# A change to a kernel

A Trainium2 kernel in Tile. Each change is traced through the code before it is run; then its result is given, and at the end why.

## The inputs

From the reference program:

~~~python
D_MODEL = 1024
BATCH = 1
SEQ = 2048
DEPTH = 1
DEC_BATCH = 8
DEC_SEQ = 4
PAST_LEN = 2048
PAGE_SIZE = 128
ATT_HEAD_DIM = 64
ATT_HEADS = (D_MODEL // 2) // ATT_HEAD_DIM
ATT_KV_HEADS = ATT_HEADS // 4
ATT_GROUP = ATT_HEADS // ATT_KV_HEADS
ATT_WIDTH = ATT_HEADS * ATT_HEAD_DIM
WINDOW = 128
NUM_BUCKETS = 32
MAX_DISTANCE = 128
HG_KEY = 128
HG_VAL = 128
HG_HEADS = (D_MODEL // 2) // HG_VAL
HG_WIDTH = HG_HEADS * HG_VAL
HG_FDIM = HG_HEADS * HG_KEY
HG_CHUNK = 64
MIX_WIDTH = ATT_WIDTH + HG_WIDTH
D_FF = ((8 * D_MODEL // 3 + 127) // 128) * 128
CONV_W = 3
RMS_EPS = 1e-6
SPLITS = (ATT_WIDTH, ATT_KV_HEADS * ATT_HEAD_DIM, ATT_KV_HEADS * ATT_HEAD_DIM,
          HG_FDIM, HG_FDIM, HG_WIDTH, HG_WIDTH)
PROJ_WIDTH = sum(SPLITS)
SPLIT_IDX = [sum(SPLITS[:i + 1]) for i in range(len(SPLITS) - 1)]
kernel_name = 'hymba_swa_sink_hgrn2_convffn_step'
_first_inputs = setup_inputs
_narrow_inputs = setup_inputs
~~~

The reference program's inputs, by name, type and shape:

~~~text
x_prompt: float32 [1, 2048, 1024]
x_sample: float32 [8, 4, 1024]
cache_k_win: float32 [1, 8, 128, 2, 64]
cache_v_win: float32 [1, 8, 128, 2, 64]
state_hgrn: float32 [1, 8, 4, 128, 128]
state_conv: float32 [1, 8, 2, 2816]
norm1_g: float32 [1, 1024]
w_in: float32 [1, 1024, 2816]
attn_sinks: float32 [1, 8]
rel_bias: float32 [32, 8]
lb_gamma: float32 [2, 512]
attn_out_g: float32 [1, 512]
hg_out_g: float32 [1, 512]
w_out: float32 [1, 1024, 1024]
norm2_g: float32 [1, 1024]
w_ffn_in: float32 [1, 1024, 5632]
conv_w: float32 [1, 3, 2816]
conv_b: float32 [1, 2816]
w_ffn_out: float32 [1, 2816, 1024]
final_g: float32 [1024]
~~~

## The kernel

This version passes the check below. Parts that the changes do not touch are left out, as marked.

~~~python
from contextlib import ExitStack
import numpy as np
import concourse.bass as bass
import concourse.tile as tile
from concourse import mybir
from concourse._compat import with_exitstack
F32 = mybir.dt.float32
F32R = mybir.dt.float32r
I32 = mybir.dt.int32
AF = mybir.ActivationFunctionType
ALU = mybir.AluOpType
AX = mybir.AxisListType
P = 128
SEQ = 2048
NS = 32
KT = 8
NH = 4
DFF = 2816
NFF = DFF // P
EPS = 1e-6
NEG = -1.0e30
LEVELS = (64, 32, 16, 8, 4, 2)
GROUPS = (2,) * 11
XTRA = 544
TQ = [512, 512, 512, 544]
BLK = [[(0, 512)]] * 3 + [[(0, 272), (272, 272)]]
V_N1, V_N2, V_NF, V_AG, V_HG, V_LB, V_CW, V_CB, V_SK, V_SR = 0, 8, 16, 24, 28, 32, 40, 106, 128, 136
V_N = 137
C_ID, C_SCAN, C_M1 = 0, 128, 672
C_N = 688
@with_exitstack
def hybrid_step(ctx, tc, ins, outs):
# ... lines 33 to 35 left out
    cst = ctx.enter_context(tc.tile_pool(name="cst", bufs=1))
    wp = ctx.enter_context(tc.tile_pool(name="wp", bufs=2))
    xp = ctx.enter_context(tc.tile_pool(name="xp", bufs=1))
    sp = ctx.enter_context(tc.tile_pool(name="sp", bufs=1))
    pg = ctx.enter_context(tc.tile_pool(name="pg", bufs=1, space=bass.MemoryType.PSUM))
    pm = ctx.enter_context(tc.tile_pool(name="pm", bufs=1, space=bass.MemoryType.PSUM))
    dp = ctx.enter_context(tc.tile_pool(name="dp", bufs=1, space=bass.MemoryType.DRAM))
    NX, NA, NB, NL, NG, NM = 49, 8, 6, 4, 3, 5
    def xx(shape, name, dt=F32):
        return xp.tile(shape, dt, tag="xx", name=name, bufs=NX)
    def ta(shape, name, dt=F32):
        return xp.tile(shape, dt, tag="ta", name=name, bufs=NA)
    def tb(shape, name, dt=F32):
        return xp.tile(shape, dt, tag="tb", name=name, bufs=NB)
    def ld(shape, name, dt=F32):
        return xp.tile(shape, dt, tag="ld", name=name, bufs=NL)
    def gbank(shape, name):
        return pg.tile(shape, F32, tag="g", name=name, bufs=NG)
    def mbank(shape, name):
        return pm.tile(shape, F32, tag="m", name=name, bufs=NM)
    def small(shape, name, bufs=4):
        return sp.tile(shape, F32, tag="s_" + name, name=name, bufs=bufs)
    def hilo(src, hi, lo):
        act(hi, src, AF.Copy)
        dve.tensor_tensor(out=lo, in0=src, in1=hi.bitcast(F32), op=ALU.subtract)
    wcount = [0]
    def weight(src, n=1024):
        i = wcount[0]
        wcount[0] += 1
        raw = wp.tile([P, 1024], F32, tag="raw", name=f"wr{i}", bufs=2)
        hi = wp.tile([P, 1024], F32R, tag="hl", name=f"wh{i}", bufs=6)
        lo = wp.tile([P, 1024], F32R, tag="hl", name=f"wl{i}", bufs=6)
        nc.sync.dma_start(raw[:, :n], src)
        hilo(raw[:, :n], hi[:, :n], lo[:, :n])
        return hi, lo
    def gemm(out, terms):
        n = 3 * len(terms)
        i = 0
        for wh, wl, xh, xl in terms:
            for a, b in ((wh, xh), (wh, xl), (wl, xh)):
                nc.tensor.matmul(out, lhsT=a, rhs=b, start=(i == 0), stop=(i == n - 1))
                i += 1
    vec = cst.tile([P, V_N], F32, tag="vec", name="vec")
    nc.sync.dma_start(vec, ins["vec"])
    con = cst.tile([P, C_N], F32, tag="con", name="con")
    nc.sync.dma_start(con, ins["con"])
    ident = con[:, C_ID:C_ID + P]
    reset = con[:, C_SCAN:C_SCAN + XTRA]
    ones = cst.tile([P, P], F32, tag="ones", name="ones")
    nc.gpsimd.memset(ones, 1.0)
    epsc = cst.tile([P, 1], F32, tag="epsc", name="epsc")
    nc.gpsimd.memset(epsc, EPS)
    def pieces(q, w=512):
        return [(0, 512)] + ([(512, NS)] if q == 3 else []) if w == 512 else BLK[q]
    def rms_rstd(acc, q, dim, name, pcs=None):
        r = xx([P, TQ[q]], f"rs_{name}")
        for o, n in (BLK[q] if pcs is None else pcs):
            ps = mbank([P, n], f"ss_{name}")
            nc.tensor.matmul(ps, lhsT=ones, rhs=acc[:, o:o + n], start=True, stop=True)
            act(r[:, o:o + n], ps, AF.Ln, scale=1.0 / dim, bias=epsc)
            act(r[:, o:o + n], r[:, o:o + n], AF.Exp, scale=-0.5)
        return r
    def norm_hilo(q, get, n, goff, dim, name):
        acc = xx([P, TQ[q]], f"acc_{name}")
        act(acc, get(0), AF.Square)
        for k in range(1, n):
            t = tb([P, TQ[q]], f"sq_{name}")
            act(t, get(k), AF.Square)
            dve.tensor_tensor(out=acc, in0=acc, in1=t, op=ALU.add)
        r = rms_rstd(acc, q, dim, name)
        his, los = [], []
        for k in range(n):
            h = ta([P, TQ[q]], f"h_{name}")
            dve.scalar_tensor_tensor(out=h, in0=get(k), scalar=vec[:, goff + k:goff + k + 1], in1=r,
                                     op0=ALU.mult, op1=ALU.mult)
            hi = xx([P, TQ[q]], f"hi_{name}{k}", F32R)
            lo = xx([P, TQ[q]], f"lo_{name}{k}", F32R)
            hilo(h, hi, lo)
            his.append(hi)
            los.append(lo)
        return his, los
    def norm1(q):
        def load(k, alloc=ld):
            t = alloc([P, TQ[q]], f"xr{q}_{k}")
            nc.sync.dma_start(t, ins[f"x{q}"][:, k, :])
            return t
        get = load
        if q == 0:
            raw = [load(k, xx) for k in range(KT)]
            get = raw.__getitem__
        return norm_hilo(q, get, KT, V_N1, 1024, f"n1{q}")
    xn = {0: norm1(0)}
    lmask = cst.tile([P, 64 * 7 + P], I32, tag="lmask", name="lmask")
# ... lines 129 to 135 left out
    scr = dp.tile([8, 384], F32, tag="scr", name="scr")
# ... lines 137 to 141 left out
    bias = []
    for h2 in range(4):
# ... lines 144 to 150 left out
        bt = cst.tile([P, 2, 256], F32, tag=f"bias{h2}", name=f"bias{h2}")
        dve.tensor_copy(bt, bps)
        bias.append(bt)
    def bias_sample():
        bias_s = xx([P, 2, 160], "bias_s")
        sel = [ld([4, 4, P], "sel") for _ in range(2)]
        for z in range(2):
            nc.sync.dma_start(sel[z], ins["sel"][:, 4 * z:4 * z + 4, :])
        sps = mbank([P, 132], "sps")
        for h in range(8):
            nc.tensor.matmul(sps, lhsT=sel[h // 4][:, h % 4, :], rhs=bias[h // 2][0:4, h % 2, 0:132],
                             start=(h == 0), stop=(h == 7))
        for z in range(2):
            act(bias_s[:, z, 0:P], sps[:, 0:P], AF.Copy)
        bnew = xx([P, 4], "bnew")
        dve.tensor_copy(bnew, sps[:, P:132])
        bneg = xx([P, 16], "bneg")
        m1 = con[:, C_M1:C_M1 + 16]
        dve.tensor_scalar(out=bneg, in0=m1, scalar1=-NEG, scalar2=NEG, op0=ALU.mult, op1=ALU.add)
        btmp = xx([P, 16, 4], "btmp")
        dve.tensor_tensor(out=btmp, in0=m1.unsqueeze(2).to_broadcast([P, 16, 4]),
                          in1=bnew.unsqueeze(1).to_broadcast([P, 16, 4]), op=ALU.mult)
        dve.tensor_tensor(out=bias_s[:, :, P:160].rearrange("p z (b t) -> p z b t", t=4),
                          in0=btmp.rearrange("p (z b) t -> p z b t", z=2),
                          in1=bneg.rearrange("p (z b) -> p z b", z=2).unsqueeze(3).to_broadcast([P, 2, 8, 4]), op=ALU.add)
        return bias_s
    lbt = cst.tile([P, 3, NH], F32, tag="lbt", name="lbt")
# ... lines 178 to 192 left out
    ctail = cst.tile([P, NFF, 2], F32, tag="ctail", name="ctail")
    nc.gpsimd.memset(ctail, 0.0)
    cst_s = cst.tile([P, NFF, 8, 2], F32, tag="cst_s", name="cst_s")
    nc.sync.dma_start(cst_s, ins["conv_s"])
    kprev = [None]
    vprev = [None]
    state = [None] * NH
    def attention(q):
        T = TQ[q]
        xh, xl = xn[q]
        kh = xx([P, T], f"kh{q}", F32R)
        kl = xx([P, T], f"kl{q}", F32R)
        vt = xx([P, T], f"vt{q}")
        kraw = xx([P, P + NS], f"kraw{q}") if q == 3 else None
        qsm = xx([P, 4, NS], f"qsm{q}") if q == 3 else None
        qh = [xx([P, T], f"qh{q}{c}", F32R) for c in range(4)]
        ql = [xx([P, T], f"ql{q}{c}", F32R) for c in range(4)]
        for u in range(6):
            wh, wl = weight(ins["w_in"][u])
            wh = wh.rearrange("p (k f) -> p k f", f=P)
            wl = wl.rearrange("p (k f) -> p k f", f=P)
            for o, n in BLK[q]:
                ps = gbank([P, n], "ga")
                gemm(ps, [(wh[:, k, :], wl[:, k, :], xh[k][:, o:o + n], xl[k][:, o:o + n]) for k in range(KT)])
                last = o + n - NS
                if u == 0:
                    hi, lo = kh[:, o:o + n], kl[:, o:o + n]
                    act(hi, ps, AF.Copy)
                    dve.tensor_tensor(out=lo, in0=ps, in1=hi.bitcast(F32), op=ALU.subtract)
                    if q == 3 and o > 0:
                        dve.tensor_copy(kraw, ps[:, n - NS - P:n])
                elif u == 1:
                    act(vt[:, o:o + n], ps, AF.Copy)
                else:
                    c = u - 2
                    hi, lo = qh[c][:, o:o + n], ql[c][:, o:o + n]
                    act(hi, ps, AF.Copy, scale=0.125)
                    dve.scalar_tensor_tensor(out=lo, in0=ps, scalar=0.125, in1=hi.bitcast(F32),
                                             op0=ALU.mult, op1=ALU.subtract)
                    if q == 3 and o > 0:
                        act(qsm[:, c, :], ps[:, n - NS:n], AF.Copy, scale=0.125)
        oat = [xx([P, T], f"oat{q}{c}") for c in range(4)]
        kj = kprev[0]
        if kj is not None:
            for t, s in zip(kj, (kh, kl)):
# ... lines 238 to 240 left out
            nc.tensor.transpose(vtp[:, j, :], vt[:, j * P:(j + 1) * P], ident)
        blocks = []
        for j in range(4):
            v = xx([P, 8, 64], "vpad", F32R)
            dve.memset(v.bitcast(F32), 0.0)
            src = vtp[:, j, :].rearrange("p (a d) -> p a d", a=2)
            act(v[:, 0:4:3, :], src, AF.Copy)
            dve.tensor_tensor(out=v[:, 4:8:3, :], in0=src, in1=v[:, 0:4:3, :].bitcast(F32), op=ALU.subtract)
            blocks.append(v)
        for j in range(4):
# ... lines 251 to 255 left out
                kc = (kh[:, (j - 1) * P:(j + 1) * P], kl[:, (j - 1) * P:(j + 1) * P])
            vb = [vprev[0] if j == 0 else blocks[j - 1], blocks[j]] if has else [blocks[j]]
            qc = slice(j * P, (j + 1) * P)
            ops = mbank([P, 4, P], "ops")
            for kv in range(2):
                r = slice(64 * kv, 64 * kv + 64)
                mx = small([P, 4], "mx")
                pt = []
                for hp in range(2):
                    sps_ = mbank([P, 2, nk], "sps")
                    for c2 in range(2):
                        c = 2 * hp + c2
                        for i, (a, b) in enumerate(((qh, kc[0]), (qh, kc[1]), (ql, kc[0]))):
                            nc.tensor.matmul(sps_[:, c2, :], lhsT=a[c][r, qc], rhs=b[r, :],
                                             start=(i == 0), stop=(i == 2))
                    p_ = ta([P, 2, nk], "pp")
                    h0 = 4 * kv + 2 * hp
# ... lines 273 to 302 left out
                        nc.tensor.matmul(ops.rearrange("p a d -> p (a d)"), lhsT=a, rhs=b.rearrange("p a d -> p (a d)"),
                                         start=(kv == 0 and kb == 0 and i == 0),
                                         stop=(kv == 1 and kb == nk // P - 1 and i == 2))
            for c in range(4):
                act(oat[c][:, qc], ops[:, c, :], AF.Copy)
        if q < 3:
            kprev[0] = tuple(sp.tile([P, 256], F32R, tag="kj", name=f"kj{q}", bufs=4) for _ in range(2))
            for t, s in zip(kprev[0], (kh, kl)):
                dve.tensor_copy(t[:, 0:P], s[:, 384:512].bitcast(F32))
        vprev[0] = blocks[3]
        if q == 3:
            attention_sample(qsm, kraw, vt, oat, bias_sample())
        return norm_hilo(q, oat.__getitem__, 4, V_AG, 512, f"an{q}")
    def attention_sample(qsm, kraw, vt, oat, bias_s):
        nc.sync.dma_start(outs["nkp"], kraw[:, 0:P])
        nc.sync.dma_start(outs["nvp"], vt[:, 384:512])
        nc.sync.dma_start(outs["nks"], kraw[:, P:P + NS])
        nc.sync.dma_start(outs["nvs"], vt[:, 512:544])
        qbd = xx([P, 8, 4, 2, 4], "qbd")
        dve.memset(qbd, 0.0)
        for kv in range(2):
            r = slice(64 * kv, 64 * kv + 64)
            dve.tensor_copy(qbd[r, :, :, kv, :], qsm[r].rearrange("p c (b t) -> p b t c", t=4))
        ck = [None, None]
        cv = [None, None]
        for z in range(2):
# ... lines 329 to 335 left out
        nc.tensor.transpose(vps, vt[:, 512:544], ident)
        vs = xx([NS, P], "vs")
        act(vs, vps, AF.Copy)
        ops = mbank([P, 8, 4, 2, 4], "opss")
        for z in range(2):
            sps_ = mbank([P, 160], "spss")
            for b in range(4):
                lq = qbd[:, 4 * z + b].rearrange("p t v c -> p (t v c)")
                nc.tensor.matmul(sps_[32 * b:32 * b + 32, 0:P], lhsT=lq, rhs=ck[z][:, b, :], start=True, stop=True)
# ... lines 345 to 373 left out
        for kv in range(2):
            r = slice(64 * kv, 64 * kv + 64)
            for c in range(4):
                dve.tensor_copy(oat[c][r, 512:544].rearrange("p (b t) -> p b t", t=4), ops[r, :, :, kv, c])
    def hgrn_values(q):
        xh, xl = xn[q]
        vh = [xx([P, 512], f"vh{q}{j}") for j in range(4)]
        if q == 3:
            vh.append(xx([NS, 512], "vhs"))
        for g in range(2):
            ws = []
            for kh in range(2):
                a, b = weight(ins["w_in"][6 + 2 * g + kh])
                ws.append((a.rearrange("p (k f) -> p k f", f=256), b.rearrange("p (k f) -> p k f", f=256)))
            for j, v in enumerate(vh):
                m = P if j < 4 else NS
                c = slice(j * P, j * P + m)
                ps = gbank([m, 256], "gv")
                gemm(ps, [(xh[k][:, c], xl[k][:, c], ws[k // 4][0][:, k % 4, :], ws[k // 4][1][:, k % 4, :])
                          for k in range(KT)])
                act(v[:, 256 * g:256 * g + 256], ps, AF.Copy)
        return vh
    def proj(q, u, name):
        xh, xl = xn[q]
        wh, wl = weight(ins["w_in"][u])
        wh = wh.rearrange("p (k f) -> p k f", f=P)
        wl = wl.rearrange("p (k f) -> p k f", f=P)
        for o, n in BLK[q]:
            ps = gbank([P, n], name)
            gemm(ps, [(wh[:, k, :], wl[:, k, :], xh[k][:, o:o + n], xl[k][:, o:o + n]) for k in range(KT)])
            yield o, n, ps
    def bview(t, b, w=512):
        return t[:, :w].rearrange("p (n two b) -> p n two b", two=2, b=b)
    def hgrn_head(q, h, vh):
        T = TQ[q]
        lbc, oml, nml = lbt[:, 0, h:h + 1], lbt[:, 1, h:h + 1], lbt[:, 2, h:h + 1]
        sg = xx([P, T], "sg")
        qs = xx([P, T], "qs")
        for o, n, ps in proj(q, 10 + 2 * h, "gf"):
            act(sg[:, o:o + n], ps, AF.Sigmoid)
        for o, n, ps in proj(q, 11 + 2 * h, "gq"):
            act(qs[:, o:o + n], ps, AF.Sigmoid)
            dve.tensor_tensor(out=qs[:, o:o + n], in0=ps, in1=qs[:, o:o + n], op=ALU.mult)
        cb = xx([P, T], "cb")
        act(cb, sg, AF.Ln, scale=oml, bias=lbc)
        dve.tensor_tensor_scan(out=cb, data0=reset[:, :T], data1=cb, initial=0.0, op0=ALU.mult, op1=ALU.add)
        qf = xx([P, T // 2], "qf")
        dve.tensor_scalar(out=qf, in0=sg[:, 1:T:2], scalar1=oml, scalar2=lbc, op0=ALU.mult, op1=ALU.add)
        dve.tensor_tensor(out=qf, in0=qf, in1=qs[:, 1:T:2], op=ALU.mult)
        kk = sg
        dve.tensor_scalar(out=kk, in0=sg, scalar1=nml, scalar2=oml, op0=ALU.mult, op1=ALU.add)
        A = xx([P, 4, P], "amat")
        dve.memset(A, 0.0)
        for li, b in enumerate(LEVELS):
            e = tb([P, 512], "lev")
            ev, cv_, qv, kv_ = bview(e, b), bview(cb, b), bview(qs, b), bview(kk, b)
# ... lines 430 to 432 left out
            act(ev[:, :, 0, :], ev[:, :, 0, :], AF.Exp, scale=-1.0)
            dve.tensor_tensor(out=ev[:, :, 1, :], in0=ev[:, :, 1, :], in1=qv[:, :, 1, :], op=ALU.mult)
            dve.tensor_tensor(out=ev[:, :, 0, :], in0=ev[:, :, 0, :], in1=kv_[:, :, 0, :], op=ALU.mult)
            ps = mbank([P, 4, 64], "lps")
            for c in range(4):
                ec = e[:, c * P:(c + 1) * P]
                nc.tensor.matmul(ps[:, c, :], lhsT=ec, rhs=bview(ec, b, P)[:, :, 1, :], start=True, stop=True)
            m = lmask[:, 64 * li:64 * li + 64].rearrange("p (n b) -> p n b", b=b)
            dve.copy_predicated(out=A.rearrange("p c (n two b) -> p c n two b", two=2, b=b)[:, :, :, 1, :],
                                mask=m.unsqueeze(1).to_broadcast([P, 4, 64 // b, b]),
                                data=ps.rearrange("p c (n b) -> p c n b", b=b))
        ps = mbank([P, 4, 64], "lps1")
        for c in range(4):
            nc.tensor.matmul(ps[:, c, :], lhsT=kk[:, c * P:(c + 1) * P], rhs=qf[:, c * 64:c * 64 + 64], start=True, stop=True)
        dve.copy_predicated(out=A[:, :, 1:P:2], mask=lmask[:, 384:448].unsqueeze(1).to_broadcast([P, 4, 64]), data=ps)
        ps = mbank([P, 4, P], "lps0")
        for c in range(4):
            nc.tensor.matmul(ps[:, c, :], lhsT=kk[:, c * P:(c + 1) * P], rhs=qs[:, c * P:(c + 1) * P], start=True, stop=True)
        dve.copy_predicated(out=A, mask=lmask[:, 448:448 + P].unsqueeze(1).to_broadcast([P, 4, P]), data=ps)
        cb4 = cb[:, :512].rearrange("p (c t) -> p c t", t=P)
        ke = xx([P, T], "ke")
# ... lines 454 to 463 left out
        ebl = small([P, 12], "ebl")
# ... lines 465 to 467 left out
        qe = xx([P, T], "qe")
# ... lines 469 to 476 left out
        hv = slice(h * P, (h + 1) * P)
        for c in range(4):
            nc.tensor.matmul(ups[:, c, :], lhsT=kt[:, c, :], rhs=vh[c][:, hv], start=True, stop=True)
        ops = mbank([P, 4, P], "oph")
        for c in range(4):
            S = state[h]
            nc.tensor.matmul(ops[:, c, :], lhsT=vh[c][:, hv], rhs=A[:, c, :], start=True, stop=S is None)
            Sn = sp.tile([P, P], F32, tag="S", name=f"S{h}", bufs=10)
            if S is None:
                dve.tensor_copy(Sn, ups[:, c, :])
            else:
# ... lines 488 to 492 left out
        pcs = [(0, 512)]
        if q == 3:
            nc.sync.dma_start(outs["nsp"][:, h, :], state[h])
            ops_s = hgrn_sample(h, kk, qs, qf, cb, ke, qe, ebl, vh[4])
            act(osq[:, 512:544], ops_s, AF.Square)
            pcs.append((512, NS))
        r = rms_rstd(osq, q, 128, f"hn{q}{h}", pcs)
        oh = xx([P, T], "oh")
        dve.tensor_tensor(out=oh[:, :512], in0=ops.rearrange("p c t -> p (c t)"), in1=r[:, :512], op=ALU.mult)
        if q == 3:
            dve.tensor_tensor(out=oh[:, 512:544], in0=ops_s, in1=r[:, 512:544], op=ALU.mult)
        return oh
    def hgrn_sample(h, kk, qs, qf, cb, ke, qe, ebl, vs):
        w = slice(512, 544)
        hv = slice(h * P, (h + 1) * P)
        e = xx([P, NS], "levs")
        ev, cv_ = bview(e, 2, NS), bview(cb[:, w], 2, NS)
        dve.tensor_tensor(out=ev, in0=cv_, in1=cv_[:, :, 0:1, 1:2].to_broadcast([P, 8, 2, 2]), op=ALU.subtract)
        act(ev[:, :, 1, :], ev[:, :, 1, :], AF.Exp)
        act(ev[:, :, 0, :], ev[:, :, 0, :], AF.Exp, scale=-1.0)
        dve.tensor_tensor(out=ev[:, :, 1, :], in0=ev[:, :, 1, :], in1=bview(qs[:, w], 2, NS)[:, :, 1, :], op=ALU.mult)
        dve.tensor_tensor(out=ev[:, :, 0, :], in0=ev[:, :, 0, :], in1=bview(kk[:, w], 2, NS)[:, :, 0, :], op=ALU.mult)
        ps = mbank([NS, 64], "lpss")
        nc.tensor.matmul(ps[:, 0:16], lhsT=e, rhs=ev[:, :, 1, :], start=True, stop=True)
        nc.tensor.matmul(ps[:, 16:32], lhsT=kk[:, w], rhs=qf[:, 256:272], start=True, stop=True)
        nc.tensor.matmul(ps[:, 32:64], lhsT=kk[:, w], rhs=qs[:, w], start=True, stop=True)
        A = xx([NS, NS], "amats")
        dve.memset(A, 0.0)
        dve.copy_predicated(out=bview(A, 2, NS)[:, :, 1, :], mask=lmask[0:NS, 320:336].rearrange("p (n b) -> p n b", b=2),
                            data=ps[:, 0:16].rearrange("p (n b) -> p n b", b=2))
        dve.copy_predicated(out=A[:, 1:NS:2], mask=lmask[0:NS, 384:400], data=ps[:, 16:32])
        dve.copy_predicated(out=A, mask=lmask[0:NS, 448:480], data=ps[:, 32:64])
        ktp = mbank([NS, P], "ktps")
        nc.tensor.transpose(ktp, ke[:, w], ident)
        kt = xx([NS, P], "kts")
        act(kt, ktp, AF.Copy)
        s0 = [ld([P, 4, P], "s0") for _ in range(2)]
        ops_s = mbank([P, NS], "ophs")
        nc.tensor.matmul(ops_s, lhsT=vs[:, hv], rhs=A, start=True, stop=False)
        for z in range(2):
            nc.sync.dma_start(s0[z], ins["st"][:, h, 4 * z:4 * z + 4, :])
            for b in range(4):
                bb = 4 * z + b
                nc.tensor.matmul(ops_s[:, 4 * bb:4 * bb + 4], lhsT=s0[z][:, b, :],
                                 rhs=qe[:, 512 + 4 * bb:516 + 4 * bb], start=False, stop=(bb == 7))
        for z in range(2):
            vm = xx([NS, 4, P], "vm")
            dve.tensor_tensor(out=vm, in0=vs[:, hv].unsqueeze(1).to_broadcast([NS, 4, P]),
                              in1=bm[:, 4 * z:4 * z + 4].unsqueeze(2).to_broadcast([NS, 4, P]), op=ALU.mult)
            ups = mbank([P, 4, P], "upss")
            nc.tensor.matmul(ups.rearrange("p b v -> p (b v)"), lhsT=kt, rhs=vm.rearrange("p b v -> p (b v)"),
                             start=True, stop=True)
            for b in range(4):
                dve.scalar_tensor_tensor(out=s0[z][:, b, :], in0=s0[z][:, b, :], scalar=ebl[:, 4 + 4 * z + b:5 + 4 * z + b],
                                         in1=ups[:, b, :], op0=ALU.mult, op1=ALU.add)
            nc.sync.dma_start(outs["nss"][:, h, 4 * z:4 * z + 4, :], s0[z])
        return ops_s
    bm = cst.tile([NS, 8], F32, tag="bm", name="bm")
    nc.sync.dma_start(bm, ins["bm"])
    def gate(q, h, oh):
        T = TQ[q]
        t = ta([P, T], "gt")
        for o, n, ps in proj(q, 18 + h, "gg"):
            act(t[:, o:o + n], ps, AF.Sigmoid)
            dve.scalar_tensor_tensor(out=t[:, o:o + n], in0=ps, scalar=vec[:, V_HG + h:V_HG + h + 1],
                                     in1=t[:, o:o + n], op0=ALU.mult, op1=ALU.mult)
        dve.tensor_tensor(out=t, in0=t, in1=oh, op=ALU.mult)
        hi = xx([P, T], f"mh{q}{h}", F32R)
        lo = xx([P, T], f"ml{q}{h}", F32R)
        hilo(t, hi, lo)
        return hi, lo
    def mixer(q):
        an = attention(q)
        vh = hgrn_values(q)
        oh = [hgrn_head(q, h, vh) for h in range(NH)]
        gt = [gate(q, h, oh[h]) for h in range(NH)]
        return an[0] + [g[0] for g in gt], an[1] + [g[1] for g in gt]
    x1 = {}
    def mixer_out(q, mix):
        t = [xx([P, TQ[q]], f"x1_{q}{u}") for u in range(KT)]
        mh, ml = mix
        for u in range(KT):
            xr = ld([P, TQ[q]], f"xo{q}_{u}")
            nc.sync.dma_start(xr, ins[f"x{q}"][:, u, :])
            wh, wl = weight(ins["w_out"][u])
            wh = wh.rearrange("p (k f) -> p k f", f=P)
            wl = wl.rearrange("p (k f) -> p k f", f=P)
            for o, n in BLK[q]:
                ps = gbank([P, n], "go")
                gemm(ps, [(wh[:, k, :], wl[:, k, :], mh[k][:, o:o + n], ml[k][:, o:o + n]) for k in range(KT)])
                dve.tensor_tensor(out=t[u][:, o:o + n], in0=xr[:, o:o + n], in1=ps, op=ALU.add)
        x1[q] = t
    def norm2(q):
        return norm_hilo(q, x1[q].__getitem__, KT, V_N2, 1024, f"n2{q}")
    def ffn_chunk(qs, x2, j):
        wa = weight(ins["w_fi"][2 * j])
        wg = weight(ins["w_fi"][2 * j + 1])
        wa = [w.rearrange("p (k f) -> p k f", f=P) for w in wa]
        wg = [w.rearrange("p (k f) -> p k f", f=P) for w in wg]
        tap = [vec[:, V_CW + 22 * i + j:V_CW + 22 * i + j + 1] for i in range(3)]
        cb = vec[:, V_CB + j:V_CB + j + 1]
        ys = []
        for q in qs:
            xh, xl = x2[q]
            T = TQ[q]
            W = 562 if q == 3 else 514
            a = tb([P, W], "fa")
            act(a[:, 0:2], ctail[:, j, :], AF.Copy)
            if q == 3:
                asv = a[:, 514:562].rearrange("p (b t) -> p b t", t=6)
                act(asv[:, :, 0:2], cst_s[:, j, :, :], AF.Copy)
            for o, n in BLK[q]:
                ps = gbank([P, n], "fpa")
                gemm(ps, [(wa[0][:, k, :], wa[1][:, k, :], xh[k][:, o:o + n], xl[k][:, o:o + n]) for k in range(KT)])
                m = min(n, 512 - o)
                act(a[:, 2 + o:2 + o + m], ps[:, 0:m], AF.Copy)
                if m < n:
                    act(asv[:, :, 2:6], ps[:, m:n].rearrange("p (b t) -> p b t", t=4), AF.Copy)
            act(ctail[:, j, :], a[:, 512:514], AF.Copy)
            if q == 3:
                act(cst_s[:, j], asv[:, :, 4:6], AF.Copy)
            s = tb([P, W - 2], "fs")
            act(s, a[:, 2:W], AF.Identity, scale=tap[2], bias=cb)
            dve.scalar_tensor_tensor(out=s, in0=a[:, 1:W - 1], scalar=tap[1], in1=s, op0=ALU.mult, op1=ALU.add)
            dve.scalar_tensor_tensor(out=s, in0=a[:, 0:W - 2], scalar=tap[0], in1=s, op0=ALU.mult, op1=ALU.add)
            act(s, s, AF.Silu)
            y = tb([P, T], "fy")
            for o, n in BLK[q]:
                ps = gbank([P, n], "fpg")
                gemm(ps, [(wg[0][:, k, :], wg[1][:, k, :], xh[k][:, o:o + n], xl[k][:, o:o + n]) for k in range(KT)])
                m = min(n, 512 - o)
                dve.tensor_tensor(out=y[:, o:o + m], in0=s[:, o:o + m], in1=ps[:, 0:m], op=ALU.mult)
                if m < n:
                    dve.tensor_tensor(out=y[:, 512:544].rearrange("p (b t) -> p b t", t=4),
                                      in0=s[:, 512:560].rearrange("p (b t) -> p b t", t=6)[:, :, 2:6],
                                      in1=ps[:, m:n].rearrange("p (b t) -> p b t", t=4), op=ALU.mult)
            yt = ta
            hi = yt([P, T], "fyh", F32R)
            lo = yt([P, T], "fyl", F32R)
            hilo(y, hi, lo)
            ys.append((hi, lo))
        return ys
    def ffn_out(qs, gi, ys):
        G = len(ys)
        for v in range(4):
            wh, wl = weight(ins[f"w_fo{gi}"][v], 256 * G)
            wh = wh[:, :256 * G].rearrange("p (j f) -> p j f", f=256)
            wl = wl[:, :256 * G].rearrange("p (j f) -> p j f", f=256)
            for qi, q in enumerate(qs):
                for u2 in range(2):
                    f = slice(u2 * P, u2 * P + P)
                    for o, n in BLK[q]:
                        ps = mbank([P, n], "fpo")
                        gemm(ps, [(wh[:, j, f], wl[:, j, f], ys[j][qi][0][:, o:o + n], ys[j][qi][1][:, o:o + n])
                                  for j in range(G)])
                        t = x1[q][2 * v + u2][:, o:o + n]
                        dve.tensor_tensor(out=t, in0=t, in1=ps, op=ALU.add)
    def final(q):
        x = x1[q]
        T = TQ[q]
        acc = xx([P, T], "facc")
        act(acc, x[0], AF.Square)
        for k in range(1, KT):
            t = tb([P, T], "fsq")
            act(t, x[k], AF.Square)
            dve.tensor_tensor(out=acc, in0=acc, in1=t, op=ALU.add)
        r = rms_rstd(acc, q, 1024, f"fin{q}")
        for k in range(KT):
            dve.scalar_tensor_tensor(out=x[k], in0=x[k], scalar=vec[:, V_NF + k:V_NF + k + 1], in1=r,
                                     op0=ALU.mult, op1=ALU.mult)
            nc.sync.dma_start(outs[f"y{q}"][:, k, :], x[k])
    for half in range(2):
        qa, qb = 2 * half, 2 * half + 1
        mix = mixer(qa)
        xn[qb] = norm1(qb)
        mixer_out(qa, mix)
        mix = mixer(qb)
        x2 = {qa: norm2(qa)}
        mixer_out(qb, mix)
        x2[qb] = norm2(qb)
        qs = (qa, qb)
        j = 0
        for gi, G in enumerate(GROUPS):
            ys = []
            for _ in range(G):
                ys.append(ffn_chunk(qs, x2, j))
                j += 1
            if gi == len(GROUPS) - 1 and half == 0:
                xn[2] = norm1(2)
            ffn_out(qs, gi, ys)
        for q in qs:
            final(q)
    nc.sync.dma_start(outs["ncp"], ctail)
    nc.sync.dma_start(outs["ncs"], cst_s)
def _buckets(n):
    n = np.maximum(n, 0)
    nf = np.maximum(n, 1).astype(np.float32)
    large = 16 + (np.log(nf / np.float32(16)) / np.float32(np.log(8.0)) * np.float32(16)).astype(np.int32)
    return np.where(n < 16, n, np.minimum(large, 31))
# ... lines 692 to 694 left out
    reset = np.ones(XTRA, np.float32)
# ... lines 696 to 720 left out
    return con, lm, onehot.astype(np.float32), msk, sel, bm, np.ascontiguousarray(np.eye(P, dtype=np.float32)[::-1])
def _tile_k(w):
    k = w.shape[0] // P
    return w.reshape(k, P, w.shape[1]).transpose(1, 0, 2).reshape(P, -1)
def _layout(i):
# ... lines 726 to 731 left out
    qa = [np.concatenate([w[:, 64 * c:64 * c + 64], w[:, 256 + 64 * c:320 + 64 * c]], 1) for c in range(4)]
    units = [_tile_k(w[:, 512:640]), _tile_k(w[:, 640:768])] + [_tile_k(t) for t in qa]
    qh, fh, ih, gh = (w[:, 768 + 512 * j:1280 + 512 * j] for j in range(4))
# ... lines 735 to 761 left out
    def col(v):
        return v.reshape(-1, P).T
    cw = i["conv_w"][0]
    lb = i["lb_gamma"]
    a["vec"] = np.ascontiguousarray(np.concatenate(
        [col(i["norm1_g"][0]), col(i["norm2_g"][0]), col(i["final_g"]), agp, col(i["hg_out_g"][0]),
         col(lb[0]), col(lb[1]), col(cw[0]), col(cw[1]), col(cw[2]), col(i["conv_b"][0]),
         np.broadcast_to(sink[None, :], (P, 8)), np.tile(sink, 16)[:, None]], 1))
# ... lines 770 to 778 left out
OUTS = {
# ... lines 780 to 786 left out
    def kv(t):
        return t.T.reshape(1, 1, P, 2, 64)
    def kvs(c, n):
        return np.concatenate([c, n.T.reshape(8, 4, P)], 1).reshape(1, 8, P, 2, 64)
# ... lines 791 to 798 left out
def kernel(**inputs):
# ... lines 800 to 803 left out
    ins = {n: nc.dram_tensor("in_" + n, a.shape, mybir.dt.from_np(a.dtype), kind="ExternalInput").ap()
           for n, a in arrays.items()}
    outs = {n: nc.dram_tensor("out_" + n, s, F32, kind="ExternalOutput").ap() for n, s in OUTS.items()}
# ... lines 807 to 811 left out
    return tuple(np.ascontiguousarray(t, dtype=np.float32) for t in res)
~~~

## The check

Each version is built for the chip and then run in the instruction-level simulator with its race detector on. The run must end, and the outputs must be finite and agree with the reference within bounds. A version can fail by a data race, a semaphore race, a deadlock, NaN or inf, wrong values, a read of memory that it has not written, or a refusal by the build. The simulator fills memory that was never written with NaN and refuses most reads of bytes that still belong to an earlier tile. Tile gives a tile its slot at its first write; tiles of one tag take their slots in the order in which the code first writes them, while other ready work may be reordered; a deadlock over slots is found when the kernel is built.

## Change 1, to the kernel above

~~~diff
--- before.py
+++ after.py
@@ -40,7 +40,7 @@
     pg = ctx.enter_context(tc.tile_pool(name="pg", bufs=1, space=bass.MemoryType.PSUM))
     pm = ctx.enter_context(tc.tile_pool(name="pm", bufs=1, space=bass.MemoryType.PSUM))
     dp = ctx.enter_context(tc.tile_pool(name="dp", bufs=1, space=bass.MemoryType.DRAM))
-    NX, NA, NB, NL, NG, NM = 49, 8, 6, 4, 3, 5
+    NX, NA, NB, NL = 48, 8, 6, 4
     def xx(shape, name, dt=F32):
         return xp.tile(shape, dt, tag="xx", name=name, bufs=NX)
     def ta(shape, name, dt=F32):
@@ -50,9 +50,13 @@
     def ld(shape, name, dt=F32):
         return xp.tile(shape, dt, tag="ld", name=name, bufs=NL)
     def gbank(shape, name):
-        return pg.tile(shape, F32, tag="g", name=name, bufs=NG)
+        return pg.tile(shape, F32, tag="g", name=name, bufs=2)
+    def sbank(shape, name):
+        return pm.tile(shape, F32, tag="s", name=name, bufs=2)
+    def obank(shape, name):
+        return pm.tile(shape, F32, tag="o", name=name, bufs=2)
     def mbank(shape, name):
-        return pm.tile(shape, F32, tag="m", name=name, bufs=NM)
+        return pm.tile(shape, F32, tag="m", name=name, bufs=2)
     def small(shape, name, bufs=4):
         return sp.tile(shape, F32, tag="s_" + name, name=name, bufs=bufs)
     def hilo(src, hi, lo):
@@ -88,7 +92,7 @@
     def pieces(q, w=512):
         return [(0, 512)] + ([(512, NS)] if q == 3 else []) if w == 512 else BLK[q]
     def rms_rstd(acc, q, dim, name, pcs=None):
-        r = xx([P, TQ[q]], f"rs_{name}")
+        r = (tb if pcs is None else xx)([P, TQ[q]], f"rs_{name}")
         for o, n in (BLK[q] if pcs is None else pcs):
             ps = mbank([P, n], f"ss_{name}")
             nc.tensor.matmul(ps, lhsT=ones, rhs=acc[:, o:o + n], start=True, stop=True)
@@ -96,7 +100,7 @@
             act(r[:, o:o + n], r[:, o:o + n], AF.Exp, scale=-0.5)
         return r
     def norm_hilo(q, get, n, goff, dim, name):
-        acc = xx([P, TQ[q]], f"acc_{name}")
+        acc = tb([P, TQ[q]], f"acc_{name}")
         act(acc, get(0), AF.Square)
         for k in range(1, n):
             t = tb([P, TQ[q]], f"sq_{name}")
@@ -195,6 +199,9 @@
     cst_s = cst.tile([P, NFF, 8, 2], F32, tag="cst_s", name="cst_s")
     nc.sync.dma_start(cst_s, ins["conv_s"])
     kprev = [None]
+    gate_ins = [None]
+    fi = [0]
+    silu_ins = [None]
     vprev = [None]
     state = [None] * NH
     def attention(q):
@@ -204,9 +211,7 @@
         kl = xx([P, T], f"kl{q}", F32R)
         vt = xx([P, T], f"vt{q}")
         kraw = xx([P, P + NS], f"kraw{q}") if q == 3 else None
-        qsm = xx([P, 4, NS], f"qsm{q}") if q == 3 else None
-        qh = [xx([P, T], f"qh{q}{c}", F32R) for c in range(4)]
-        ql = [xx([P, T], f"ql{q}{c}", F32R) for c in range(4)]
+        qo = xp.tile([P, 4, T], F32, tag="qo", name=f"qo{q}", bufs=1)
         for u in range(6):
             wh, wl = weight(ins["w_in"][u])
             wh = wh.rearrange("p (k f) -> p k f", f=P)
@@ -218,20 +223,14 @@
                 if u == 0:
                     hi, lo = kh[:, o:o + n], kl[:, o:o + n]
                     act(hi, ps, AF.Copy)
-                    dve.tensor_tensor(out=lo, in0=ps, in1=hi.bitcast(F32), op=ALU.subtract)
+                    kins = dve.tensor_tensor(out=lo, in0=ps, in1=hi.bitcast(F32), op=ALU.subtract)
                     if q == 3 and o > 0:
                         dve.tensor_copy(kraw, ps[:, n - NS - P:n])
                 elif u == 1:
                     act(vt[:, o:o + n], ps, AF.Copy)
                 else:
                     c = u - 2
-                    hi, lo = qh[c][:, o:o + n], ql[c][:, o:o + n]
-                    act(hi, ps, AF.Copy, scale=0.125)
-                    dve.scalar_tensor_tensor(out=lo, in0=ps, scalar=0.125, in1=hi.bitcast(F32),
-                                             op0=ALU.mult, op1=ALU.subtract)
-                    if q == 3 and o > 0:
-                        act(qsm[:, c, :], ps[:, n - NS:n], AF.Copy, scale=0.125)
-        oat = [xx([P, T], f"oat{q}{c}") for c in range(4)]
+                    act(qo[:, c, o:o + n], ps, AF.Copy, scale=0.125)
         kj = kprev[0]
         if kj is not None:
             for t, s in zip(kj, (kh, kl)):
@@ -242,7 +241,8 @@
         blocks = []
         for j in range(4):
             v = xx([P, 8, 64], "vpad", F32R)
-            dve.memset(v.bitcast(F32), 0.0)
+            with tc.issue_after(kins.ins):
+                dve.memset(v.bitcast(F32), 0.0)
             src = vtp[:, j, :].rearrange("p (a d) -> p a d", a=2)
             act(v[:, 0:4:3, :], src, AF.Copy)
             dve.tensor_tensor(out=v[:, 4:8:3, :], in0=src, in1=v[:, 0:4:3, :].bitcast(F32), op=ALU.subtract)
@@ -256,17 +256,20 @@
                 kc = (kh[:, (j - 1) * P:(j + 1) * P], kl[:, (j - 1) * P:(j + 1) * P])
             vb = [vprev[0] if j == 0 else blocks[j - 1], blocks[j]] if has else [blocks[j]]
             qc = slice(j * P, (j + 1) * P)
-            ops = mbank([P, 4, P], "ops")
+            qh = tb([P, 4, P], "qh", F32R)
+            ql = tb([P, 4, P], "ql", F32R)
+            hilo(qo[:, :, qc], qh, ql)
+            ops = obank([P, 4, P], "ops")
             for kv in range(2):
                 r = slice(64 * kv, 64 * kv + 64)
                 mx = small([P, 4], "mx")
                 pt = []
                 for hp in range(2):
-                    sps_ = mbank([P, 2, nk], "sps")
+                    sps_ = sbank([P, 2, nk], "sps")
                     for c2 in range(2):
                         c = 2 * hp + c2
                         for i, (a, b) in enumerate(((qh, kc[0]), (qh, kc[1]), (ql, kc[0]))):
-                            nc.tensor.matmul(sps_[:, c2, :], lhsT=a[c][r, qc], rhs=b[r, :],
+                            nc.tensor.matmul(sps_[:, c2, :], lhsT=a[r, c, :], rhs=b[r, :],
                                              start=(i == 0), stop=(i == 2))
                     p_ = ta([P, 2, nk], "pp")
                     h0 = 4 * kv + 2 * hp
@@ -303,26 +306,26 @@
                         nc.tensor.matmul(ops.rearrange("p a d -> p (a d)"), lhsT=a, rhs=b.rearrange("p a d -> p (a d)"),
                                          start=(kv == 0 and kb == 0 and i == 0),
                                          stop=(kv == 1 and kb == nk // P - 1 and i == 2))
-            for c in range(4):
-                act(oat[c][:, qc], ops[:, c, :], AF.Copy)
+            act(qo[:, :, qc], ops, AF.Copy)
         if q < 3:
-            kprev[0] = tuple(sp.tile([P, 256], F32R, tag="kj", name=f"kj{q}", bufs=4) for _ in range(2))
+            kprev[0] = tuple(sp.tile([P, 256], F32R, tag="kj", name=f"kj{q}", bufs=2) for _ in range(2))
             for t, s in zip(kprev[0], (kh, kl)):
                 dve.tensor_copy(t[:, 0:P], s[:, 384:512].bitcast(F32))
         vprev[0] = blocks[3]
         if q == 3:
-            attention_sample(qsm, kraw, vt, oat, bias_sample())
-        return norm_hilo(q, oat.__getitem__, 4, V_AG, 512, f"an{q}")
-    def attention_sample(qsm, kraw, vt, oat, bias_s):
+            attention_sample(qo, kraw, vt, bias_sample(), kins)
+        return norm_hilo(q, lambda c: qo[:, c, :], 4, V_AG, 512, f"an{q}")
+    def attention_sample(qo, kraw, vt, bias_s, kins):
         nc.sync.dma_start(outs["nkp"], kraw[:, 0:P])
         nc.sync.dma_start(outs["nvp"], vt[:, 384:512])
         nc.sync.dma_start(outs["nks"], kraw[:, P:P + NS])
         nc.sync.dma_start(outs["nvs"], vt[:, 512:544])
         qbd = xx([P, 8, 4, 2, 4], "qbd")
-        dve.memset(qbd, 0.0)
+        with tc.issue_after(kins.ins):
+            dve.memset(qbd, 0.0)
         for kv in range(2):
             r = slice(64 * kv, 64 * kv + 64)
-            dve.tensor_copy(qbd[r, :, :, kv, :], qsm[r].rearrange("p c (b t) -> p b t c", t=4))
+            dve.tensor_copy(qbd[r, :, :, kv, :], qo[r, :, 512:544].rearrange("p c (b t) -> p b t c", t=4))
         ck = [None, None]
         cv = [None, None]
         for z in range(2):
@@ -336,9 +339,9 @@
         nc.tensor.transpose(vps, vt[:, 512:544], ident)
         vs = xx([NS, P], "vs")
         act(vs, vps, AF.Copy)
-        ops = mbank([P, 8, 4, 2, 4], "opss")
+        ops = obank([P, 8, 4, 2, 4], "opss")
         for z in range(2):
-            sps_ = mbank([P, 160], "spss")
+            sps_ = sbank([P, 160], "spss")
             for b in range(4):
                 lq = qbd[:, 4 * z + b].rearrange("p t v c -> p (t v c)")
                 nc.tensor.matmul(sps_[32 * b:32 * b + 32, 0:P], lhsT=lq, rhs=ck[z][:, b, :], start=True, stop=True)
@@ -374,7 +377,7 @@
         for kv in range(2):
             r = slice(64 * kv, 64 * kv + 64)
             for c in range(4):
-                dve.tensor_copy(oat[c][r, 512:544].rearrange("p (b t) -> p b t", t=4), ops[r, :, :, kv, c])
+                dve.tensor_copy(qo[r, c, 512:544].rearrange("p (b t) -> p b t", t=4), ops[r, :, :, kv, c])
     def hgrn_values(q):
         xh, xl = xn[q]
         vh = [xx([P, 512], f"vh{q}{j}") for j in range(4)]
@@ -410,20 +413,21 @@
         sg = xx([P, T], "sg")
         qs = xx([P, T], "qs")
         for o, n, ps in proj(q, 10 + 2 * h, "gf"):
-            act(sg[:, o:o + n], ps, AF.Sigmoid)
+            gate_ins[0] = act(sg[:, o:o + n], ps, AF.Sigmoid)
         for o, n, ps in proj(q, 11 + 2 * h, "gq"):
             act(qs[:, o:o + n], ps, AF.Sigmoid)
             dve.tensor_tensor(out=qs[:, o:o + n], in0=ps, in1=qs[:, o:o + n], op=ALU.mult)
         cb = xx([P, T], "cb")
         act(cb, sg, AF.Ln, scale=oml, bias=lbc)
-        dve.tensor_tensor_scan(out=cb, data0=reset[:, :T], data1=cb, initial=0.0, op0=ALU.mult, op1=ALU.add)
+        scan = dve.tensor_tensor_scan(out=cb, data0=reset[:, :T], data1=cb, initial=0.0, op0=ALU.mult, op1=ALU.add)
         qf = xx([P, T // 2], "qf")
         dve.tensor_scalar(out=qf, in0=sg[:, 1:T:2], scalar1=oml, scalar2=lbc, op0=ALU.mult, op1=ALU.add)
         dve.tensor_tensor(out=qf, in0=qf, in1=qs[:, 1:T:2], op=ALU.mult)
         kk = sg
         dve.tensor_scalar(out=kk, in0=sg, scalar1=nml, scalar2=oml, op0=ALU.mult, op1=ALU.add)
         A = xx([P, 4, P], "amat")
-        dve.memset(A, 0.0)
+        with tc.issue_after(scan.ins):
+            dve.memset(A, 0.0)
         for li, b in enumerate(LEVELS):
             e = tb([P, 512], "lev")
             ev, cv_, qv, kv_ = bview(e, b), bview(cb, b), bview(qs, b), bview(kk, b)
@@ -433,7 +437,7 @@
             act(ev[:, :, 0, :], ev[:, :, 0, :], AF.Exp, scale=-1.0)
             dve.tensor_tensor(out=ev[:, :, 1, :], in0=ev[:, :, 1, :], in1=qv[:, :, 1, :], op=ALU.mult)
             dve.tensor_tensor(out=ev[:, :, 0, :], in0=ev[:, :, 0, :], in1=kv_[:, :, 0, :], op=ALU.mult)
-            ps = mbank([P, 4, 64], "lps")
+            ps = sbank([P, 4, 64], "lps")
             for c in range(4):
                 ec = e[:, c * P:(c + 1) * P]
                 nc.tensor.matmul(ps[:, c, :], lhsT=ec, rhs=bview(ec, b, P)[:, :, 1, :], start=True, stop=True)
@@ -441,11 +445,11 @@
             dve.copy_predicated(out=A.rearrange("p c (n two b) -> p c n two b", two=2, b=b)[:, :, :, 1, :],
                                 mask=m.unsqueeze(1).to_broadcast([P, 4, 64 // b, b]),
                                 data=ps.rearrange("p c (n b) -> p c n b", b=b))
-        ps = mbank([P, 4, 64], "lps1")
+        ps = sbank([P, 4, 64], "lps1")
         for c in range(4):
             nc.tensor.matmul(ps[:, c, :], lhsT=kk[:, c * P:(c + 1) * P], rhs=qf[:, c * 64:c * 64 + 64], start=True, stop=True)
         dve.copy_predicated(out=A[:, :, 1:P:2], mask=lmask[:, 384:448].unsqueeze(1).to_broadcast([P, 4, 64]), data=ps)
-        ps = mbank([P, 4, P], "lps0")
+        ps = sbank([P, 4, P], "lps0")
         for c in range(4):
             nc.tensor.matmul(ps[:, c, :], lhsT=kk[:, c * P:(c + 1) * P], rhs=qs[:, c * P:(c + 1) * P], start=True, stop=True)
         dve.copy_predicated(out=A, mask=lmask[:, 448:448 + P].unsqueeze(1).to_broadcast([P, 4, P]), data=ps)
@@ -477,11 +481,11 @@
         hv = slice(h * P, (h + 1) * P)
         for c in range(4):
             nc.tensor.matmul(ups[:, c, :], lhsT=kt[:, c, :], rhs=vh[c][:, hv], start=True, stop=True)
-        ops = mbank([P, 4, P], "oph")
+        ops = obank([P, 4, P], "oph")
         for c in range(4):
             S = state[h]
             nc.tensor.matmul(ops[:, c, :], lhsT=vh[c][:, hv], rhs=A[:, c, :], start=True, stop=S is None)
-            Sn = sp.tile([P, P], F32, tag="S", name=f"S{h}", bufs=10)
+            Sn = sp.tile([P, P], F32, tag="S", name=f"S{h}", bufs=8)
             if S is None:
                 dve.tensor_copy(Sn, ups[:, c, :])
             else:
@@ -493,7 +497,7 @@
         pcs = [(0, 512)]
         if q == 3:
             nc.sync.dma_start(outs["nsp"][:, h, :], state[h])
-            ops_s = hgrn_sample(h, kk, qs, qf, cb, ke, qe, ebl, vh[4])
+            ops_s = hgrn_sample(h, kk, qs, qf, cb, ke, qe, ebl, vh[4], scan)
             act(osq[:, 512:544], ops_s, AF.Square)
             pcs.append((512, NS))
         r = rms_rstd(osq, q, 128, f"hn{q}{h}", pcs)
@@ -502,7 +506,7 @@
         if q == 3:
             dve.tensor_tensor(out=oh[:, 512:544], in0=ops_s, in1=r[:, 512:544], op=ALU.mult)
         return oh
-    def hgrn_sample(h, kk, qs, qf, cb, ke, qe, ebl, vs):
+    def hgrn_sample(h, kk, qs, qf, cb, ke, qe, ebl, vs, scan):
         w = slice(512, 544)
         hv = slice(h * P, (h + 1) * P)
         e = xx([P, NS], "levs")
@@ -517,7 +521,8 @@
         nc.tensor.matmul(ps[:, 16:32], lhsT=kk[:, w], rhs=qf[:, 256:272], start=True, stop=True)
         nc.tensor.matmul(ps[:, 32:64], lhsT=kk[:, w], rhs=qs[:, w], start=True, stop=True)
         A = xx([NS, NS], "amats")
-        dve.memset(A, 0.0)
+        with tc.issue_after(scan.ins):
+            dve.memset(A, 0.0)
         dve.copy_predicated(out=bview(A, 2, NS)[:, :, 1, :], mask=lmask[0:NS, 320:336].rearrange("p (n b) -> p n b", b=2),
                             data=ps[:, 0:16].rearrange("p (n b) -> p n b", b=2))
         dve.copy_predicated(out=A[:, 1:NS:2], mask=lmask[0:NS, 384:400], data=ps[:, 16:32])
@@ -527,7 +532,7 @@
         kt = xx([NS, P], "kts")
         act(kt, ktp, AF.Copy)
         s0 = [ld([P, 4, P], "s0") for _ in range(2)]
-        ops_s = mbank([P, NS], "ophs")
+        ops_s = obank([P, NS], "ophs")
         nc.tensor.matmul(ops_s, lhsT=vs[:, hv], rhs=A, start=True, stop=False)
         for z in range(2):
             nc.sync.dma_start(s0[z], ins["st"][:, h, 4 * z:4 * z + 4, :])
@@ -595,12 +600,13 @@
         for q in qs:
             xh, xl = x2[q]
             T = TQ[q]
-            W = 562 if q == 3 else 514
-            a = tb([P, W], "fa")
+            a = tb([P, 514], "fa")
             act(a[:, 0:2], ctail[:, j, :], AF.Copy)
+            parts = [(a[:, 0:512], a[:, 1:513], a[:, 2:514])]
             if q == 3:
-                asv = a[:, 514:562].rearrange("p (b t) -> p b t", t=6)
+                asv = small([P, 8, 6], "fas", 2)
                 act(asv[:, :, 0:2], cst_s[:, j, :, :], AF.Copy)
+                parts.append((asv[:, :, 0:4], asv[:, :, 1:5], asv[:, :, 2:6]))
             for o, n in BLK[q]:
                 ps = gbank([P, n], "fpa")
                 gemm(ps, [(wa[0][:, k, :], wa[1][:, k, :], xh[k][:, o:o + n], xl[k][:, o:o + n]) for k in range(KT)])
@@ -611,21 +617,18 @@
             act(ctail[:, j, :], a[:, 512:514], AF.Copy)
             if q == 3:
                 act(cst_s[:, j], asv[:, :, 4:6], AF.Copy)
-            s = tb([P, W - 2], "fs")
-            act(s, a[:, 2:W], AF.Identity, scale=tap[2], bias=cb)
-            dve.scalar_tensor_tensor(out=s, in0=a[:, 1:W - 1], scalar=tap[1], in1=s, op0=ALU.mult, op1=ALU.add)
-            dve.scalar_tensor_tensor(out=s, in0=a[:, 0:W - 2], scalar=tap[0], in1=s, op0=ALU.mult, op1=ALU.add)
-            act(s, s, AF.Silu)
+            s = tb([P, T], "fs")
+            outs_ = [s[:, 0:512], s[:, 512:T].rearrange("p (b t) -> p b t", t=4)]
+            for (a0, a1, a2), so in zip(parts, outs_):
+                act(so, a2, AF.Identity, scale=tap[2], bias=cb)
+                dve.scalar_tensor_tensor(out=so, in0=a1, scalar=tap[1], in1=so, op0=ALU.mult, op1=ALU.add)
+                dve.scalar_tensor_tensor(out=so, in0=a0, scalar=tap[0], in1=so, op0=ALU.mult, op1=ALU.add)
+            silu_ins[0] = act(s, s, AF.Silu)
             y = tb([P, T], "fy")
             for o, n in BLK[q]:
                 ps = gbank([P, n], "fpg")
                 gemm(ps, [(wg[0][:, k, :], wg[1][:, k, :], xh[k][:, o:o + n], xl[k][:, o:o + n]) for k in range(KT)])
-                m = min(n, 512 - o)
-                dve.tensor_tensor(out=y[:, o:o + m], in0=s[:, o:o + m], in1=ps[:, 0:m], op=ALU.mult)
-                if m < n:
-                    dve.tensor_tensor(out=y[:, 512:544].rearrange("p (b t) -> p b t", t=4),
-                                      in0=s[:, 512:560].rearrange("p (b t) -> p b t", t=6)[:, :, 2:6],
-                                      in1=ps[:, m:n].rearrange("p (b t) -> p b t", t=4), op=ALU.mult)
+                dve.tensor_tensor(out=y[:, o:o + n], in0=s[:, o:o + n], in1=ps, op=ALU.mult)
             yt = ta
             hi = yt([P, T], "fyh", F32R)
             lo = yt([P, T], "fyl", F32R)
@@ -642,7 +645,8 @@
                 for u2 in range(2):
                     f = slice(u2 * P, u2 * P + P)
                     for o, n in BLK[q]:
-                        ps = mbank([P, n], "fpo")
+                        fi[0] += 1
+                        ps = (sbank, obank, mbank)[fi[0] % 3]([P, n], "fpo")
                         gemm(ps, [(wh[:, j, f], wl[:, j, f], ys[j][qi][0][:, o:o + n], ys[j][qi][1][:, o:o + n])
                                   for j in range(G)])
                         t = x1[q][2 * v + u2][:, o:o + n]
@@ -650,7 +654,7 @@
     def final(q):
         x = x1[q]
         T = TQ[q]
-        acc = xx([P, T], "facc")
+        acc = tb([P, T], "facc")
         act(acc, x[0], AF.Square)
         for k in range(1, KT):
             t = tb([P, T], "fsq")
@@ -664,10 +668,12 @@
     for half in range(2):
         qa, qb = 2 * half, 2 * half + 1
         mix = mixer(qa)
-        xn[qb] = norm1(qb)
+        with tc.issue_after(gate_ins[0].ins):
+            xn[qb] = norm1(qb)
         mixer_out(qa, mix)
         mix = mixer(qb)
-        x2 = {qa: norm2(qa)}
+        with tc.issue_after(gate_ins[0].ins):
+            x2 = {qa: norm2(qa)}
         mixer_out(qb, mix)
         x2[qb] = norm2(qb)
         qs = (qa, qb)
@@ -678,7 +684,8 @@
                 ys.append(ffn_chunk(qs, x2, j))
                 j += 1
             if gi == len(GROUPS) - 1 and half == 0:
-                xn[2] = norm1(2)
+                with tc.issue_after(silu_ins[0].ins):
+                    xn[2] = norm1(2)
             ffn_out(qs, gi, ys)
         for q in qs:
             final(q)
~~~

### Trace

1. The diff in order.
 - `NX` 49 to 48. PSUM tags g 3 + m 5 become g, s, o, m with 2 each.
 - `rms_rstd` (when `pcs is None`), `norm_hilo` and `final` take `r` and `acc` from tb.
 - `qh`, `ql`, `oat`, `qsm` leave xx. One `qo` [P,4,T] with bufs=1 replaces them; `qh`/`ql` become [P,4,P] tb tiles per block.
 - Memsets of `v`, `qbd` and the two `A` tiles go under `issue_after`.
 - `kj` bufs 4 to 2, `S` 10 to 8.
 - Score tiles use tag s, outputs tag o.
 - `ffn_chunk` puts the sample part of `a` in `fas`, and `s` becomes [P,T]. `fpo` rotates over s, o, m.
 - The calls `norm1(qb)`, `norm2(qa)` and `norm1(2)` go under `issue_after`.

2. PSUM: 4 tags × 2 = 8 banks, and the largest tile is 512 or 544/2 = 272 fp32, within 2 KiB. In `hgrn_head` at q = 3, `ops` (oph) and `ops_s` (ophs) are live together: 2 tag-o slots, both available. In m, `lpss`, `ktps`, `upss` and `upss` follow one another, and each is read out before the third needs a slot. The state updates that read `ups` are partly left out. `fpo` holds one slot per group and is drained by the DVE add.

3. SBUF bytes per partition, after the change.
 - xx 48 × 2176 = 104448; ta 8 × 2176 = 17408; tb 6 × 2176 = 13056; ld 4 × 2176 = 8704.
 - raw 8192; hl 6 × 4096 = 24576; `qo` 4 × 544 × 4 = 8704.
 - kj 2 × 1024 = 2048; S 8 × 512 = 4096; `fas` 2 × 192 = 384; mx and ebl 384.
 - Constants printed: vec 576, con 2752, ones 512, epsc 32, lmask 2304, bias 8192, lbt 64, ctail 192, cst_s 1408, bm 32 = 16064.
 - Sum 208064. The Trainium skill's SBUF page gives about 208 KiB usable. That leaves about 4,800 bytes for unseen small tiles. The same sum before was about 204800, so growth is near 3.2 KiB. Unseen allocations prevent a total, and no overflow is shown.

4. Does `qo` lose data by being both query and output? `hilo(qo[:, :, qc], qh, ql)` reads block j, and then `act(qo[:, :, qc], ops, AF.Copy)` writes the same block. `ops` depends on `qh`/`ql`, so the read is first. Columns 512:544 are read into `qbd` before the late `qo[r, c, 512:544]` writes, and that dependency is on the same tile. For q = 0..2 only 0:512 exists, all written by `act(qo[:, c, o:o + n], ...)`.

5. Operands: `lhsT=a[r, c, :]` is 64 partitions × 128 columns starting at 0 or 64, and `rhs=b[r, :]` starts equally. Both are F32R written through `hilo`. Legal and initialised.

6. Convolution. For q = 3 the parts are three shifts of `a` and of `asv` (0:4, 1:5, 2:6). `s[:, 512:544]` receives 8 × 4 values. Blocks (0,272) and (272,272) of `y` then match the gate's columns. For q < 3, `s[:, 512:T]` is an empty slice that is rearranged but dropped by `zip`; whether the builder accepts an empty view is not shown, so nothing rests on it.

7. `issue_after` edges. `gate_ins[0]` at `norm1(qb)` is the sigmoid of head 3 of the finished `mixer(qa)`, earlier in the code. `silu_ins[0]` is the last chunk's Silu. `kins` and `scan` precede their memsets. All edges point backwards, on one engine.

8. tb with 6 slots: does `acc` pin anything? `norm_hilo` needs acc + one t, then r. Attention needs `qh` and `ql` per block in the printed lines. A chunk needs a, s, y per q. Each is freed by its own consumers, so these fit.

9. kj: attention(1) reads the two q = 0 tiles at j = 0, and the two new ones are written after. S: four states plus one new is 5 of 8.

10. Does xx with 48 slots cover every live set? Attention at q = 1: xn 16, x1[0] 8, kh, kl, vt 3, blocks 4, and vprev 1 = 32, before an's 8. hgrn at q = 1 holds x1[0] 8, xn 16, an 8, vh 4, the new vprev 1, earlier oh up to 3 = 40, plus head temporaries sg, qs, cb, qf, A, ke, qe and others. That is near 48, but some lines are left out, so it cannot be closed as a count; sg and the like are freed progressively.

11. The feed-forward of half 0, where all the lines are printed. After `mixer_out(1)` the xx holders are:
 - x1[0] 8 and x1[1] 8, read by `ffn_out` and `final`;
 - x2[0] hi/lo, 16, read by every `ffn_chunk`;
 - x2[1] hi/lo, 16, being made by `norm2(1)`.
 That is 48. Is anything else from xx alive? `v = xx([P, 8, 64], "vpad", F32R)` is unchanged, and `vprev[0] = blocks[3]` keeps attention(1)'s fourth block. Attention(2) takes it: `vb = [vprev[0] if j == 0 else blocks[j - 1], blocks[j]] if has`. The `has` line is left out, but `kprev[0]` is filled for every q < 3 for this same previous window, so q = 2, j = 0 has one. That is a 49th tile.

12. The old count agrees: 16 + 32 + 1 = 49 = old `NX`. The old `r` in xx was freed once all eight `h` were in ta, before the last `hi`/`lo` were needed. Moving `acc` and `r` to tb removes transient slots from that set, but not the `vpad` tile, so 48 is one short.

13. Follow the last tile. x1[0] 8 + x1[1] 8 + x2[0] 16 + vpad 1 = 33, leaving 15 slots. `hi_n210`, `lo_n210`, … take 15, up to `hi_n217`. `lo_n217` needs a 16th. Could one be freed first?
 - vpad needs attention(2), which needs xn[2]. Its tiles are first written later in tag xx, behind `lo_n217`.
 - x1 needs `ffn_out` and `final`, whose ys need q = 1.
 - x2[0] needs the q = 0 part of all 22 chunks. Chunk 0 holds 4 hl tiles (wa, wg) until its q = 1 gemm has read `xl[7]`, which is `lo_n217`. hl has 6 slots, so chunk 1 gets only wa and chunk 2 gets none.
 - x2[1] tiles are read by those same chunks.
 No holder can release, so the wait is circular.

14. Half 1 has no later reader of `vprev`, so 48 would suffice there; half 0 comes first.

15. Weighing: the cycle of steps 11 to 13 is certain on any schedule, because the first-write order within xx is fixed and every holder waits on `lo_n217`. Space (step 3) and the empty view (step 6) remain unproven. The forecast is a slot deadlock, found when the kernel is built, at the end of `norm2(1)`.

Verdict before the run: it deadlocks (chance of passing: 8 in 100).

### Result

The version deadlocked.

~~~text
DeadlockException: Deadlock detected!
Tile fas_16673 (needed by I-16674, InstActivation from kernel.py::608) is waiting for a slot of tag 's_fas' of pool 'sp' (bufs=2); all of that tag's slots are held by fas_16055, fas_16256.
Tile wh63_5181 (needed by I-5184, InstActivation from kernel.py::63) is waiting for a slot of tag 'hl' of pool 'wp' (bufs=6); all of that tag's slots are held by wh60_5033, wh61_5039, wh62_5175, wl60_5034, wl61_5040, wl62_5176.
Tile xr2_4_9696 (needed by I-9697, InstDMACopy from kernel.py::124) is waiting for a slot of tag 'ld' of pool 'xp' (bufs=4); all of that tag's slots are held by xr2_0_9677, xr2_1_9681, xr2_2_9686, xr2_3_9691.
Tile wr65_5354 (needed by I-5357, InstDMACopy from kernel.py::72) is waiting for a slot of tag 'raw' of pool 'wp' (bufs=2); all of that tag's slots are held by wr63_5180, wr64_5316.
Tile lo_n217_5029 (needed by I-5031, InstTensorTensor from kernel.py::64) is waiting for a slot of tag 'xx' of pool 'xp' (bufs=48); all of that tag's slots are held by hi_n200_4630, hi_n201_4636, hi_n202_4642, hi_n203_4648, hi_n204_4654, hi_n205_4660, hi_n206_4666, hi_n207_4672, hi_n210_4986, hi_n211_4992, hi_n212_4998, hi_n213_5004, hi_n214_5010, hi_n215_5016, hi_n216_5022, hi_n217_5028, lo_n200_4631, lo_n201_4637, lo_n202_4643, lo_n203_4649, lo_n204_4655, lo_n205_4661, lo_n206_4667, lo_n207_4673, lo_n210_4987, lo_n211_4993, lo_n212_4999, lo_n213_5005, lo_n214_5011, lo_n215_5017, lo_n216_5023 [cut]
Tile fpa_5188 (needed by I-5189, InstMatmult from kernel.py::80) is waiting for a slot of tag 'g' of pool 'pg' (bufs=2); all of that tag's slots are held by fpa_5111, fpg_5144.
If the tiles on a line above must be live at the same time, raise bufs= for their tag or give some of them another tag.
  line 814, in kernel: with tile.TileContext(nc) as tc:
~~~

## Trying a fix

Steps 11 to 13 found this fault. The message names `lo_n217_5029`, tag `xx`, bufs=48; its cut holder list prints 31 `x2` tiles. The unprinted 17 match 16 `x1` tiles and the `vpad`. Parking that one in idle `ld` capacity keeps `NX` at 48 and adds no SBUF.

~~~diff
--- before.py
+++ after.py
@@ -312,5 +312,7 @@
             for t, s in zip(kprev[0], (kh, kl)):
                 dve.tensor_copy(t[:, 0:P], s[:, 384:512].bitcast(F32))
-        vprev[0] = blocks[3]
+        if q < 3:
+            vprev[0] = ld([P, 8, 64], "vkeep", F32R)
+            dve.tensor_copy(vprev[0], blocks[3].bitcast(F32))
         if q == 3:
             attention_sample(qo, kraw, vt, bias_sample(), kins)
~~~

The feed-forward of half 0 then holds 8 + 8 + 16 + 16 = 48 `xx` tiles. The copy needs 2048 bytes, within a 2176-byte `ld` slot. Three `ld` slots still stream the `xr` and `xo` loads, and the first block of attention(3) frees the parked tile before `sel`. The risks are left-out uses of `ld`, the sample path at q = 3 on 48 slots, and the unproven space total; none is shown to fail. Chance of passing: 77 in 100.

The patched version passed the check.

The run confirms that the block carried by `vprev[0]` was the tile too many; it was not run on a chip. The patch cures the fault and keeps `NX` at 48. It gives up one of four `ld` slots from the copy until the next window's first block, and adds a DVE copy for each of q = 0, 1 and 2. The `ld` slots were not idle, as the text before the patch has it: the message shows all four held by `xr2_0` to `xr2_3` while `xr2_4` waits, so the parked tile leaves these loads three. Raising `NX` to 49 is another place, for 2176 more bytes. That this first block reads the parked tile rests on the left-out `has` line.

## Why change 1 failed

The rule comes from the check's description and the message: a tile takes its slot at its first write, in code order within a tag, and a tile beyond bufs waits until a holder's last use. When every holder's release depends on the waiting tile, the build reports a deadlock. Before the change, `NX` of 49 held exactly the `x1` and `x2` tiles of q = 0 and q = 1, the two windows of half 0, and the carried block.

On a chip. The build stops while the instructions are being ordered, so no program exists and nothing reaches a chip.

The trace in hindsight. The forecast was right. Steps 11 to 13 decided it and hold. Step 5 is wrong on one point that does not touch the forecast: only `qh` and `ql` are written through `hilo`. `kh` and `kl` are written by a direct `act` and `dve.tensor_tensor`, and the first columns of the carried `kj` tiles by `dve.tensor_copy`.

Step 11 rests on the left-out `has` line, and the printed part of the list does not show `vpad`; the repair, which moves only that block, supports the count. Steps 2, 3 and 10 also touched left-out lines. The passing run settles the doubts of steps 3 and 6: the patched version adds no slot to the printed 208064 bytes and builds, and its patch leaves the empty `s[:, 512:T]` view as it was. It closes step 10 for the patched version only, where 48 slots sufficed with the carried block parked elsewhere.

To carry over. When a change lowers the bufs of a shared tag or adds tiles to it, count the tiles live at the fullest point, including one carried in a Python variable such as `vprev[0]` to a later iteration. Then check whether any holder can be released without the waiting tile.
